# A change to a kernel

A Trainium2 kernel in Tile. Each change is traced through the code before it is run; then its result is given, and at the end why.

## The inputs

From the reference program:

~~~python
D_MODEL = 1024
BATCH = 1
SEQ = 256
DEPTH = 2
N_EVEN = (DEPTH + 1) // 2
N_ODD = DEPTH // 2
EPS = 1e-6
GLA_HEADS = 4
GLA_DK = 64
GLA_DV = 128
GLA_RANK = 16
GLA_TAU = 16.0
GLA_CHUNK = 64
GLA_QK = GLA_HEADS * GLA_DK
GLA_V = GLA_HEADS * GLA_DV
SWA_HEADS = 8
SWA_KV_HEADS = 2
SWA_HEAD_DIM = 64
SWA_GROUP = SWA_HEADS // SWA_KV_HEADS
WINDOW = 128
SWA_BLOCK = 128
SWA_Q = SWA_HEADS * SWA_HEAD_DIM
SWA_KV = SWA_KV_HEADS * SWA_HEAD_DIM
N_BUCKETS = 32
MAX_DISTANCE = 128
IN_SPLITS = (GLA_QK, GLA_QK, GLA_V, GLA_V, GLA_RANK, SWA_Q, SWA_KV, SWA_KV)
IN_COLS = GLA_QK + GLA_QK + GLA_V + GLA_V + GLA_RANK + SWA_Q + SWA_KV + SWA_KV
MIX_OUT = GLA_V + SWA_Q
POOL_WINDOWS = (2, 4, 8, 16)
POOL_GROUP = D_MODEL // 4
D_FF = 4 * D_MODEL
DEPTH_2 = 1
PLE_DIM = 256
MOBA_HEADS = 8
MOBA_HEAD_DIM = D_MODEL // 16
MOBA_WIDTH = MOBA_HEADS * MOBA_HEAD_DIM
MOBA_BLOCK = 256
MOBA_TOPK = 3
MOBA_Q_CHUNK = 64
RET_HEADS = 4
RET_HEAD_DIM = D_MODEL // 8
RET_CHUNK = 256
def setup_inputs(seed=0):
    out = dict(first_inputs(seed))
    for name, value in second_inputs(seed + 1).items():
        if name != "x":
            out[name + "_2"] = value
    return out
def setup_inputs(seed=0):
    import zlib
    import numpy as np
    out = dict(_drawn_inputs(seed))
    spreads = {}
    factors = {'gla_b_gate': 6.075,
     'gla_norm_w': 5.666,
     'attn_sinks': 8.0,
     'attn_norm_2': 3.161,
     'ret_norm_2': 7.448,
     'ffn_norm_2': 11.904,
     'conv_b_2': 31.371,
     'ple_norm_2': 200.0,
     'final_norm_2': 23.822,
     'p_2': 8.0,
     'w_ple_2': 8.0,
     'w_ple_gate_2': 8.0}
    for name, (base, spread) in spreads.items():
        noise = np.random.default_rng([zlib.crc32(name.encode()), seed]).standard_normal(out[name].shape)
        drawn = base * np.exp(spread * noise) if base else spread * noise
        out[name] = __import__('jax').numpy.asarray(drawn.astype(out[name].dtype))
    for name, factor in factors.items():
        out[name] = (out[name] * factor).astype(out[name].dtype)
    return out
~~~

## The kernel

This version passes the check below. Parts that the changes do not touch are left out, as marked.

~~~python
# ... lines 1 to 4 stand in the diff
from concourse import mybir
from concourse.masks import make_identity
from concourse._compat import with_exitstack
F32 = mybir.dt.float32
F32R = mybir.dt.float32r
BF16 = mybir.dt.bfloat16
I32 = mybir.dt.int32
AF = mybir.ActivationFunctionType
ALU = mybir.AluOpType
AX = mybir.AxisListType
P = 128
S = 256
D = 1024
KC = 8
UNIT = 2048
HALF = 1024
EPS = 1e-6
GN_EPS = 1e-5
WINDOWS = (2, 4, 8, 16)
NEG = -1e30
def kform(w, kper):
    k, n = w.shape
    u = k // (P * kper)
    return w.reshape(u, kper, P, n).transpose(0, 2, 1, 3).reshape(u, P, kper * n)
def bform(w, nper=2 * P):
    k, n = w.shape
    u = n // nper
    return w.reshape(k // P, P, u, nper).transpose(2, 1, 0, 3).reshape(u, P, (k // P) * nper)
def cols(v):
    return v.reshape(-1, P).T
COL = {}
def _col_layout():
    at = 0
# ... lines 38 to 46 left out
def buckets(dist):
    half = 16
# ... lines 49 to 66 left out
    sm = np.ones((P, 2 * S), np.float32)
# ... lines 68 to 77 left out
    dec = np.where(t >= 0, np.exp(log_g[None, :, None] * np.maximum(t, 0)), 0.0) * P ** -0.5
# ... lines 79 to 86 left out
def pack(inputs):
# ... lines 88 to 101 left out
    out["ada_bp"] = np.stack([a["ada_b"][1, 0][:D], a["ada_b"][1, 0][D : 2 * D]])
    cp = [cols(a["c"][0])]
    for l in range(2):
        for j in range(2):
            cp += [cols(a["norm_w"][l, j]), cols(a["ada_b"][l, j][:D]), cols(a["ada_b"][l, j][D : 2 * D])]
    cp += [cols(a["attn_norm_2"][0]), cols(a["ffn_norm_2"][0]), cols(a["ple_norm_2"][0])]
# ... lines 108 to 114 stand in the diff
        w[:, :256], w[:, 256:512], w[:, 512:1024], w[:, 1024:1536], w[:, 1536:1552], w[:, 1552:2064], w[:, 2064:2192], w[:, 2192:2320],
    )
    sqh = sq.reshape(D, 2, 4, 64).transpose(0, 2, 1, 3).reshape(D, 512)
    out["wa"] = kform(np.concatenate([gv, gg], axis=1), 2)
# ... lines 119 to 127 stand in the diff
    w = a["w_in_2"][0]
    mq, mk, mv, rq, rk, rv, rg = (w[:, i * 512 : (i + 1) * 512] for i in range(7))
    out["w_vv"] = kform(np.concatenate([mv, rv], axis=1), 2)
    out["w_qk"] = np.concatenate([bform(mq), bform(mk), bform(rq), bform(rk)], axis=0)
    out["w_rg"] = kform(rg, 4)
    out["w_out_2"] = kform(a["w_out_2"][0], 2)
# ... lines 134 to 141 left out
class Ada:
    pass
class Job:
    def __init__(self, load, parts):
        self.load, self.parts = load, list(parts)
    def fetch(self):
# ... lines 148 to 153 stand in the diff
        v = lambda t: t.rearrange("p (k n) -> p k n", k=self.per)
        self.parts = [(v(h), v(l)) for _, h, l in parts]
# ... lines 156 to 161 stand in the diff
    def __init__(self, ctx, tc, a, out):
        self.tc, self.nc, self.a, self.out = tc, tc.nc, a, out
        PS = bass.MemoryType.PSUM
        pool = lambda name, bufs=1, **k: ctx.enter_context(tc.tile_pool(name=name, bufs=bufs, **k))
        self.cp = pool("const")
        self.rawp = pool("raw", 6)
        self.wp = pool("split", 17)
        self.hp = pool("acts", 2)
        self.gp = pool("work", 14)
        self.tp = pool("small", 24)
# ... lines 172 to 178 stand in the diff
    def by_hand(self):
        return self.tc.manual_schedule(engines={mybir.EngineType.DVE, mybir.EngineType.Activation})
    def table(self, name="natural_log_exp_and_others"):
        self.tc.keep_in_program_order(self.nc.scalar.preload_act_table_set(name))
    def name(self, s):
        self.uid += 1
        return f"{s}_{self.uid}"
    def g(self, shape, name="g", dtype=F32):
        n = int(np.prod(shape[1:]))
        assert n <= (2048 if dtype == BF16 else 1024)
        t = self.gp.tile([shape[0], n], dtype, tag="g", name=self.name(name))
        if len(shape) == 2:
# ... lines 191 to 203 stand in the diff
        at, n = COL[name]
        return self.colpack[:, at : at + n] if i is None else self.colpack[:, at + i : at + i + 1]
    def row(self, tensor_ap, n, name):
        t = self.g([P, n], name) if n >= 512 else self.cp.tile([P, n], F32, name=name)
        self.dma(t, bass.AP(tensor=tensor_ap.tensor, offset=tensor_ap.offset, ap=[[0, P], [1, n]]))
        return t
    def bg(self, n=1, ahead=1):
        for _ in range(n):
            if not self.bgq:
                return
            for j in self.bgq[:ahead]:
                j.fetch()
            self.bgq[0].parts.pop(0)()
            if not self.bgq[0].parts:
                self.bgq.pop(0)
# ... lines 219 to 221 left out
    def take(self, job, ahead=1):
        while job in self.bgq:
            self.bg(1, ahead)
        return job.w
    def unit_job(self, src, k, n=UNIT):
        def load():
            job.upper, job.lower, job.w = self.unit_halves(self.fetch(src, n), k)
        def part(i):
# ... lines 230 to 235 stand in the diff
        self.nc.vector.tensor_sub(lo, src, hi.bitcast(F32))
    def fetch(self, src, n=UNIT):
        raws = [self.rawp.tile([P, HALF], F32, tag="raw", name=self.name("raw")) for _ in range(0, n, HALF)]
        for i, t in enumerate(raws):
            self.dma(t, src[:, i * HALF : i * HALF + HALF])
        return raws
    def unit_halves(self, raws, k):
        tile = lambda s: self.wp.tile([P, HALF], F32R, tag="half", name=self.name(s))
# ... lines 244 to 247 left out
    def unit(self, src, k, n=UNIT):
# ... lines 249 to 258 left out
    def aform(self, out, xT, w, tb, ks, first, last, c0=0):
        n = out.shape[-1]
        ts = slice(tb * P, tb * P + P)
        for i, (kx, kw) in enumerate(ks):
# ... lines 263 to 272 left out
        for i, (kx, kw) in enumerate(ks):
# ... lines 274 to 280 left out
    def acts(self, name="hT"):
        return (
            self.hp.tile([P, KC, S], F32R, tag="hh", name=self.name(name)),
            self.hp.tile([P, KC, S], F32R, tag="hl", name=self.name(name)),
        )
    def rsig(self, out, ms, scale, eps):
        t = self.sm(int(np.prod(out.shape[1:])), "ln")
        if len(out.shape) == 3:
            t = t.rearrange("p (a b) -> p a b", a=out.shape[1])
        self.nc.scalar.activation(t, ms, AF.Ln, bias=eps, scale=scale)
        self.nc.scalar.activation(out, t, AF.Exp, scale=-0.5)
    def squares(self, src, vector=False):
# ... lines 293 to 299 left out
    def root(self, t):
        r = self.sm(1, "r")
        self.rsig(r, t, 1.0 / D, self.eps)
        return r
    def rms(self, src, vector=False):
# ... lines 305 to 309 left out
    def chain(self, tb, xT, A, B=None, x=None, r=None, how="d"):
# ... lines 311 to 324 left out
        def turn(together=False, shared=False):
# ... lines 326 to 353 left out
    def update(self, tb, acc, G=None):
# ... lines 355 to 366 left out
        ts = [self.g([P, 512], "gy") for _ in range(2)]
# ... lines 368 to 388 left out
            def load():
                job.w = self.fetch(a["ada_ss"][l, j, kc])
# ... lines 391 to 397 left out
            def load():
                if i == 0:
                    o.acc[key] = self.ap.tile([P, D], F32, tag="acc", name=self.name("racc"))
                    nc.gpsimd.memset(o.acc[key], 0.0)
                    nc.gpsimd.dma_start(o.acc[key][0:1, :], bias)
                job.w = self.fetch(src[i])
# ... lines 404 to 435 left out
        o.acc = {}
        o.ss, o.ab = ss, ab
# ... lines 438 to 446 left out
    def finals(self, accs, xT, units, mid, end, first=True):
        ws = [u() for u, _ in units]
        while self.bgq:
            self.bg()
        for tb in range(2):
# ... lines 452 to 455 left out
    def tok_split(self, src, xT, kc0, tb, scale=None):
# ... lines 457 to 469 left out
        cp = self.cp
        self.ident = cp.tile([P, P], F32, name="ident")
# ... lines 472 to 476 left out
        self.eps = cp.tile([P, 1], F32, name="eps")
# ... lines 478 to 481 left out
        self.dma(self.crow, bass.AP(tensor=a["c"].tensor, offset=a["c"].offset, ap=[[0, P], [1, D]]))
# ... lines 483 to 485 left out
        for tb in range(2):
# ... lines 487 to 498 left out
    def scores(self, tb, q, k, bias, nsink, order, fill=0):
        nc = self.nc
        nk = P * (tb + 1)
        per = 512 // nk
        s = [self.g([P, 4, S], "sc") for _ in range(2)]
        nm = self.sm(8, "nm")
        den = self.sm(8, "den")
        for p0 in range(0, 8, per):
            hh = order[p0 : p0 + per]
# ... lines 508 to 521 left out
        if nsink is not None:
            es = self.sm(8, "es")
            nc.vector.tensor_sub(es, nm, nsink)
            nc.scalar.activation(es, es, AF.Exp)
            nc.vector.tensor_add(den, den, es)
# ... lines 527 to 538 stand in the diff
                for i in range(4):
                    nc.tensor.transpose(b[:, i], s[hg][:, i, kb * P : kb * P + P], self.ident)
                nc.scalar.copy(pT[:, kb], b)
        def products():
            o = self.bank("o").rearrange("p (h d) -> p h d", h=8)
            for p in range(8):
# ... lines 545 to 555 stand in the diff
            def load():
                job.w = [self.g([P, D], "ada") for _ in range(2)]
                for t in range(2):
                    self.dma(job.w[t], a["ada_ss"][0, 0, kc][:, t * D : t * D + D])
            job = Job(load, [lambda: None])
            return job
# ... lines 562 to 568 left out
        self.bgq = jobs
# ... lines 570 to 575 left out
        xT = self.acts("h0")
# ... lines 577 to 579 left out
        for tb in range(2):
            nc.vector.tensor_scalar_mul(xn[tb], self.x[tb], rs[tb])
        def turn(h):
            for tb in range(2):
                b = self.bank("tr")
                for i in range(4):
                    kc = 4 * h + i
                    nc.tensor.transpose(b[:, i * P : i * P + P], xn[tb][:, kc * P : kc * P + P], self.ident)
                nc.scalar.copy(xnT[h][:, :, tb * P : tb * P + P], b.rearrange("p (a b) -> p a b", a=4))
# ... lines 589 to 613 left out
        accs = self.accs()
# ... lines 615 to 623 left out
        banks = [self.bank("fm").rearrange("p (a b) -> p a b", a=2) for _ in range(4)]
        for i in range(4):
# ... lines 626 to 638 left out
            wb = weights(wbs[i], low)
# ... lines 640 to 644 left out
            if i == 2:
                o.wg = self.g([16, S], "wg")
                self.dma(o.wg, a["gla_wg"])
                o.smask = self.g([P, 512], "smask")
                self.dma(o.smask, a["smask"])
                o.cmask = self.cp.tile([P, P], I32, name="cmask")
# ... lines 651 to 864 stand in the diff
        end(accs)
    def pooling(self, ad):
        nc, a = self.nc, self.a
        o = Ada()
        pT = self.acts("pl")
        band = [self.g([P, 2, 4, P], "band"), self.g([P, 1, 4, P], "band")]
        src = a["band"].rearrange("p (b g t) -> p b g t", b=3, g=4)
# ... lines 872 to 874 left out
        def load():
            upper, lower, o.w = self.unit_halves(self.fetch(a["pool_w"]), 8)
            o.acc = self.accs()
            for f in upper:
                f()
            def rest():
                for f in lower:
                    f()
            return rest
        halves = [slice(i * 512, i * 512 + 512) for i in range(2)]
        def scaled(tb):
            h = self.g([P, D], "ht")
            ht.append(h)
            for hs in halves:
                nc.vector.tensor_mul(h[:, hs], self.x[tb][:, hs], ad.Arow[:, hs])
# ... lines 890 to 909 left out
        o.load, o.scaled, o.norm, o.pool, o.mix = load, scaled, norm, pool, mix
# ... lines 911 to 913 left out
        allk = [(k, k) for k in range(KC)]
# ... lines 915 to 926 left out
        def load():
            fetch()
            for u in range(len(srcs)):
                upper(u)
                lower(u)
        o.fetch, o.upper, o.lower = fetch, upper, lower
        def run(tb, post=None, between=None):
# ... lines 934 to 955 left out
        o.load, o.run = load, run
        return o
    def mlp(self, l, xT, en, mid, end):
        nc, a = self.nc, self.a
        allk = [(k, k) for k in range(KC)]
        E, R = self.E, self.R
# ... lines 962 to 977 left out
        accs = None
        down = lambda d: self.unit(a["w2"][l, d], 2)
        ks = [(0, 0), (1, 1)]
        for u in range(E, 16):
            post(u, first[0] if u == E else up(u))
            d = u - E
            w = down(d)
            if accs is None:
# ... lines 986 to 992 stand in the diff
    def mixer2_entry(self, xT):
        nc, a = self.nc, self.a
        o = Ada()
        def load():
            o.ws = [self.unit(a["w_vv"][u], 2) for u in range(4)]
            o.accs = self.accs()
            o.mv, o.rv = self.g([P, 2, 512], "mv"), self.g([P, 2, 512], "rv")
        def run(tb, between=None):
# ... lines 1001 to 1006 left out
        o.load, o.run = load, run
        return o
    def mixer2(self, xT, en, mid, end):
        nc, a = self.nc, self.a
        allk = [(k, k) for k in range(KC)]
        en.run(1)
        mv, rv = en.mv, en.rv
        both = self.g([P, 10, P], "alibi", BF16)
# ... lines 1015 to 1021 left out
        def project(dst, i, j, scale=1.0):
# ... lines 1023 to 1032 left out
        mT = self.acts("m2")
        half = lambda h: slice((h % 2) * 64, (h % 2) * 64 + 64)
# ... lines 1035 to 1038 left out
        order = [0, 2, 4, 6, 1, 3, 5, 7]
        def m_scores(tb):
            return self.scores(
                tb,
                lambda h, tb: mq[half(h), h // 2, tb * P : tb * P + P],
                lambda h, nk: mk[half(h), h // 2, :nk],
                alibi,
                None,
# ... lines 1047 to 1053 stand in the diff
        self.dma(dec, a["decay"].rearrange("p (h t) -> p h t", h=4))
        s0 = m_scores(0)
        project(rq, 2, 0)
        m_values(0, s0)
        s1 = m_scores(1)
# ... lines 1059 to 1064 left out
        for hg in range(2):
# ... lines 1066 to 1075 left out
        ws = [self.unit(a["w_rg"][u], 4) for u in range(2)]
        gw = self.g([P, 2, 512], "rgw")
# ... lines 1078 to 1108 left out
        accs = self.accs()
        for tb in range(2):
# ... lines 1111 to 1113 left out
    def ffn(self, xT, en, mid, end):
        nc, a = self.nc, self.a
        allk = [(k, k) for k in range(KC)]
# ... lines 1117 to 1136 left out
        E, R = 4, 4
# ... lines 1138 to 1140 left out
        accs = None
# ... lines 1142 to 1163 left out
        pT = (ph[:, 0], ph[:, 1])
        self.split(pT[0], pT[1], pr.rearrange("p (a b) -> p a b", a=2))
        out = [self.g([P, D], "ple") for _ in range(2)]
        def half(tb):
            for h in range(2):
                hs = slice(h * 512, h * 512 + 512)
                b = self.bank("ple")
                self.aform(b, pT, w, tb, [(0, 0), (1, 1)], True, True, hs.start)
                nc.scalar.copy(out[tb][:, hs], b)
        return out, half
    def run(self):
        nc, a = self.nc, self.a
        self.setup()
        ad = {(l, j): self.ada(l, j, self.r_pool if (l, j) == (1, 0) else None) for l in range(2) for j in range(2)}
        E = self.E
        def link(chain, en, fill=0):
            turn = chain(1)
            en.load()
            def between():
                turn()
                self.bg(fill, 2)
            en.run(0, between=between)
        h1 = self.acts("h1")
        e1 = self.entry([a["w1"][0, u] for u in range(E)], h1)
        def c1(tb, accs):
            self.update(tb, accs[tb], ad[0, 0].G)
            return self.chain(tb, h1, ad[0, 1].A, ad[0, 1].B, how="m")
        d = ad[1, 0]
        def end1(accs):
            fin = lambda f: Job(None, [f])
            self.bgq = (
                ad[0, 1].g_jobs()
                + d.p_jobs()
                + [fin(ad[0, 1].g_fin)]
                + d.q_jobs()
                + [fin(d.p_fin)]
                + d.g_jobs()
                + [fin(d.q_fin)]
# ... lines 1202 to 1208 stand in the diff
            pl = box["pl"] = self.pooling(d)
            with self.by_hand():
                self.update(0, accs[0], ad[0, 1].G)
                sq = self.squares(self.x[0])
                pl.scaled(0)
                r = self.root(sq)
# ... lines 1215 to 1217 left out
        def end(accs):
# ... lines 1219 to 1222 left out
            G, A, B = d.G, ad[1, 1].A, ad[1, 1].B
            with self.by_hand():
                e3.upper(0)
                mul, add = self.gated(1, accs[1], ad[0, 1].G)
# ... lines 1227 to 1268 left out
        self.bgq = ad[1, 1].g_jobs() + [Job(None, [lambda: None, ad[1, 1].g_fin])]
# ... lines 1270 to 1315 left out
                def __init__(g, tb, at, n):
                    g.tb, g.n, g.hs = tb, n, slice(at, at + n)
                    g.b = self.bank("pg")[:, :n]
                    for u in range(4):
                        self.aform(g.b, box["h6"], ws[u], tb, [(2 * u, 0), (2 * u + 1, 1)], u == 0, u == 3, at)
# ... lines 1321 to 1327 left out
                def sums(g, ss):
                    nc.scalar.activation(g.sg, self.x[g.tb][:, g.hs], AF.Square, accum_out=ss)
                def scaled(g, o):
                    x = self.x[g.tb][:, g.hs]
                    nc.vector.tensor_mul(o[:, g.hs], x, box["fin2"][:, g.hs])
# ... lines 1333 to 1394 left out
~~~

## The check

Each version is built for the chip and then run in the instruction-level simulator with its race detector on. The run must end, and the outputs must be finite and agree with the reference within bounds. A version can fail by a data race, a semaphore race, a deadlock, NaN or inf, wrong values, a read of memory that it has not written, or a refusal by the build. The simulator fills memory that was never written with NaN and refuses most reads of bytes that still belong to an earlier tile. Tile gives a tile its slot at its first write; tiles of one tag take their slots in the order in which the code first writes them, while other ready work may be reordered; a deadlock over slots is found when the kernel is built. The race detector takes semaphore waits and drains, with what follows from them, as order. Queue order serves between TensorE's matmuls and transposes, except in the row-tile case below; on another engine it does not order a compute instruction's write after an earlier compute instruction's read, whatever the distance. It also counts as data races, when nothing orders them, two engines on one PSUM bank and 32-partition quadrant, reads included; two matmuls from different row tiles of one tiling mode into one bank and quadrant; and two Pool instructions in which different Q7 cores both read or both write the same 16 partitions, the cores being counted from each operand's start partition. A wait on an engine's compute instruction covers its earlier compute instructions. Most reads of SBUF or PSUM bytes last written under another tensor's name are refused, padding included.

## Change 1, to the kernel above

~~~diff
--- before.py
+++ after.py
@@ -1,4 +1,4 @@
-from contextlib import ExitStack
+from contextlib import ExitStack, nullcontext
 import numpy as np
 import concourse.bass as bass
 import concourse.tile as tile
@@ -108,7 +108,7 @@
     cp += [cols(a["conv_w_2"][0][k]) for k in range(3)] + [cols(a["conv_b_2"][0]), cols(a["gla_b_gate"][0]), cols(a["gla_norm_w"][0])]
     out["colpack"] = np.concatenate(cp, axis=1)
     out["rowpack"] = np.concatenate(
-        [a["final_norm_w"], a["pool_scale"][0], a["final_norm_2"], a["ret_norm_2"][0], a["attn_sinks"][0], a["norm_w"][1, 0]]
+        [a["final_norm_w"], a["pool_scale"][0], a["final_norm_2"], a["ret_norm_2"][0], a["attn_sinks"][0].reshape(2, 4).T.reshape(8), a["norm_w"][1, 0]]
     )
     w = a["attn_w_in"][0]
     gq, gk, gv, gg, glr, sq, sk, sv = (
@@ -119,9 +119,11 @@
     out["wb"] = kform(np.concatenate([gq, gk, sk, sv, sqh[:, :128], glr, np.zeros((D, 112), np.float32)], axis=1), 2)
     out["wsq1"] = bform(sqh[:, 128:256], P)[0]
     out["wsq2"] = bform(sqh[:, 256:512])[0]
-    out["w_out"] = kform(a["attn_w_out"][0], 2)
+    wo = a["attn_w_out"][0]
+    wo = np.concatenate([wo[:512], wo[512:].reshape(2, 4, 64, D).transpose(1, 0, 2, 3).reshape(512, D)])
+    out["w_out"] = kform(wo, 2)
     out["gla_wg"] = a["gla_w_gate"][0]
-    out["rel_bias"] = a["rel_bias"]
+    out["rel_bias"] = a["rel_bias"].reshape(-1, 2, 4).transpose(0, 2, 1).reshape(-1, 8)
     out["pool_w"] = a["pool_w"][0].reshape(4, 2, P, 256).transpose(2, 0, 1, 3).reshape(P, UNIT)
     out["w1"] = np.stack([bform(a["mlp_w1"][l]) for l in range(2)])
     out["w2"] = np.stack([kform(a["mlp_w2"][l], 2) for l in range(2)])
@@ -148,6 +150,12 @@
         if self.load:
             self.load()
             self.load = None
+FILL = (1, 0, 1, 1, 1, 0, 4, 1, 0, 0, 2, 0, 2, 0, 2, 1, 1, 3, 0, 0, 2, 3, 2, 4, 10, 6, 0, 1, 1)
+MLP_FILL = (4, 4, 3, 4, 2, 4, 2, 4, 3, 4, 4, 5)
+LINK_FILL = 9
+AHEAD = 4
+ORDER = "gggwmgwmmmwwmmmm"
+PLAIN = (True, False)
 class Weights:
     def __init__(self, parts, k):
         self.per = k // len(parts)
@@ -156,6 +164,14 @@
     def chunk(self, k, c0, c1):
         h, l = self.parts[k // self.per]
         return h[:, k % self.per, c0:c1], l[:, k % self.per, c0:c1]
+class Sums:
+    def __init__(self, banks):
+        self.banks, self.shape = banks, (P, 512 * len(banks))
+    def __getitem__(self, at):
+        a, b, _ = at[1].indices(self.shape[1])
+        i = a // 512
+        assert b <= 512 * i + 512
+        return self.banks[i][:, a - 512 * i : b - 512 * i]
 class Net:
     E = 4
     R = 4
@@ -172,7 +188,7 @@
         self.dgp = pool("diag", 2)
         self.ap = pool("rows", 2)
         self.bgq = []
-        self.accp = pool("acc", 2, space=PS)
+        self.accp = pool("acc", 4, space=PS)
         self.wkp = pool("wk", 4, space=PS)
         self.dp = pool("dram", 1, space=bass.MemoryType.DRAM)
         self.uid = 0
@@ -191,13 +207,17 @@
             return t
         if len(shape) == 3:
             return t.rearrange("p (a b) -> p a b", a=shape[1])
+        if len(shape) == 5:
+            return t.rearrange("p (a b c d) -> p a b c d", a=shape[1], b=shape[2], c=shape[3])
         return t.rearrange("p (a b c) -> p a b c", a=shape[1], b=shape[2])
     def sm(self, n, name="s"):
         return self.tp.tile([P, 16], F32, tag="sm", name=self.name(name))[:, :n]
     def bank(self, name="bk"):
         return self.wkp.tile([P, 512], F32, tag="wk", name=self.name(name))
     def accs(self):
-        return [self.accp.tile([P, D], F32, tag="acc", name=self.name("acc")) for _ in range(2)]
+        return [Sums([self.acc_bank() for _ in range(2)]) for _ in range(2)]
+    def acc_bank(self):
+        return self.accp.tile([P, 512], F32, tag="acc", name=self.name("acc"))
     def dma(self, out, in_):
         self.nc.sync.dma_start(out, in_)
     def col(self, name, i=None):
@@ -230,6 +250,14 @@
             job.upper[i]()
             job.lower[i]()
         job = Job(load, [lambda i=i: part(i) for i in range(n // HALF)])
+        return job
+    def plain_job(self, src, k):
+        def load():
+            ts = [self.wp.tile([P, HALF], F32, tag="half", name=self.name("plain")) for _ in range(2)]
+            for i, t in enumerate(ts):
+                self.dma(t, src[:, i * HALF : i * HALF + HALF])
+            job.w = ts
+        job = Job(load, [lambda: None])
         return job
     def split(self, hi, lo, src):
         self.nc.scalar.copy(hi, src)
@@ -527,12 +555,13 @@
         rd = self.sm(8, "rd")
         nc.vector.reciprocal(rd, den)
         return s, rd
-    def values(self, tb, state, v, order):
+    def values(self, tb, state, v, order, ow):
         nc = self.nc
         s, rd = state
         pTs = []
+        both = self.g([P, 2, 1, 4, P], "pT") if tb == 0 else None
         for hg in range(2):
-            pT = self.g([P, tb + 1, 4, P], "pT")
+            pT = both[:, hg] if tb == 0 else self.g([P, 2, 4, P], "pT")
             pTs.append(pT)
             for kb in range(tb + 1):
                 b = self.bank("pt").rearrange("p (a b) -> p a b", a=4)
@@ -545,11 +574,10 @@
                 h = order[p]
                 for kb in range(tb + 1):
                     nc.tensor.matmul(o[:, h], pTs[p // 4][:, kb, p % 4], v(h, kb), start=kb == 0, stop=kb == tb)
-            ow = self.g([P, 512], "ow")
             nc.vector.tensor_mul(ow.rearrange("p (h d) -> p h d", h=8), o, rd[:, :, None].to_broadcast([P, 8, 64]))
             return ow
         return products
-    def hybrid_start(self, ad):
+    def hybrid_start(self, ad, jsq):
         nc, a = self.nc, self.a
         o = Ada()
         def ss_job(kc):
@@ -651,214 +679,331 @@
                 self.dma(o.cmask, a["cmask"])
                 o.flip = self.cp.tile([P, P], F32, name="flip")
                 self.dma(o.flip, a["flip"])
+            if i == 3:
                 o.bias = [self.g([P, 4, S], "bias") for _ in range(2)]
                 for t in range(2):
                     by_query = bass.AP(tensor=scr.tensor, offset=scr.offset + 4 * t * 384, ap=[[1, P], [384, 4], [1, S]])
                     self.dma(o.bias[t], by_query)
-            if i == 3:
-                o.gw = self.g([P, 2, 512], "gw")
-                self.table("silu_and_others")
+                o.w1 = self.take(jsq[0], 3)
+                o.gv = self.g([P, 2, 512], "gv")
                 for tb in range(2):
-                    nc.scalar.activation(o.gw[:, tb], accs[tb][:, 512:], AF.Silu)
-                self.table()
-            for f in (7, 6, 5, 4, 3, 2, 1, 0):
-                self.bform(banks[f // 2][:, f % 2], xT, wb, f * P, [(2 * i, 0), (2 * i + 1, 1)], i == 0 and f % 2 == 1, i == 3)
-                if i == 3 and f == 6:
-                    o.glr = self.cp.tile([16, S], F32, name="glr")
-                    nc.scalar.copy(o.glr, banks[3][:16, 1])
-                    o.sq = self.g([P, 4, S], "sq")
-                    nc.scalar.activation(o.sq[:, 0], banks[3][:, 0], AF.Copy, scale=0.125)
-                if i == 3 and f == 4:
-                    for t in range(2):
-                        nc.tensor.matmul(banks[3][:, t], o.wg[:, t * P : t * P + P], o.glr, start=True, stop=True)
+                    nc.vector.tensor_copy(o.gv[:, tb], accs[tb][:, :512])
+                o.w2 = self.take(jsq[1], 3)
+            with self.tc.manual_schedule(engines={mybir.EngineType.PE}) if i == 3 else nullcontext():
+                for f in (7, 6, 5, 4, 3, 2, 1, 0):
+                    self.bform(banks[f // 2][:, f % 2], xT, wb, f * P, [(2 * i, 0), (2 * i + 1, 1)], i == 0 and f % 2 == 1, i == 3)
+                    if i == 3 and f == 6:
+                        o.glr = self.cp.tile([16, S], F32, name="glr")
+                        nc.scalar.copy(o.glr, banks[3][:16, 1])
+                        o.sq = self.g([P, 4, S], "sq")
+                        nc.scalar.activation(o.sq[:, 0], banks[3][:, 0], AF.Copy, scale=0.125)
+                    if i == 3 and f == 4:
+                        for t in range(2):
+                            nc.tensor.matmul(banks[3][:, t], o.wg[:, t * P : t * P + P], o.glr, start=True, stop=True)
         nc.vector.tensor_scalar_mul(o.sink, o.sink, -1.0)
         o.xT, o.accs, o.banks = xT, accs, banks
         return o
     def hybrid(self, ad, nxt, mid, end):
         nc, a = self.nc, self.a
         jsq = [self.unit_job(a["wsq1"], KC, 1024), self.unit_job(a["wsq2"], KC)]
-        jwo = [self.unit_job(a["w_out"][u], 2) for u in range(4)]
+        jwo = [(self.plain_job if PLAIN[u // 2] else self.unit_job)(a["w_out"][u], 2) for u in range(4)]
         g, m = ad.g_jobs(), nxt.s_jobs()
-        self.bgq = jsq + g[:2] + jwo[:2] + g[2:] + jwo[2:] + m
+        its = {"g": iter(g), "w": iter(jwo), "m": iter(m)}
+        self.bgq = jsq + [next(its[c]) for c in ORDER]
         with self.tc.manual_schedule(engines={mybir.EngineType.DVE, mybir.EngineType.Activation, mybir.EngineType.SP}):
-            o = self.hybrid_start(ad)
-        xT, accs0, banks = o.xT, o.accs, o.banks
-        wg, smask, cmask, sink, flip, bias = o.wg, o.smask, o.cmask, o.sink, o.flip, o.bias
-        allk = [(k, k) for k in range(KC)]
-        sq, lg = o.sq, banks[3]
-        gw = o.gw
-        gv = self.g([P, 2, 512], "gv")
-        skT = self.g([P, 2, S], "skv")
-        az = self.g([P, 2, S], "az")
-        la = self.g([P, 2, S], "la")
-        cs = self.g([P, 2 * S], "cs")
-        k_sb = self.g([P, 2, S], "gk")
-        q_sb = self.g([P, 2, S], "gq")
-        e1, e2, e3f = (self.g([P, 2 * S], f"e{i}") for i in (1, 2, 3))
-        flat = lambda t: t.rearrange("p a b -> p (a b)")
-        chunks = lambda t: t.rearrange("p (c t) -> p c t", c=8)
-        sv = self.g([P, 2, P], "sv")
-        ke = self.g([P, 2, 2, P], "ke")
-        mT = self.acts()
-        aTs = []
-        for tb in range(2):
-            aTs.append(self.g([P, 2, 2, P], "aT"))
-            nc.gpsimd.memset(aTs[tb].rearrange("p a b c -> p (a b c)"), 0.0)
-        half = lambda h: slice((h // 4) * 64, (h // 4) * 64 + 64)
-        order = list(range(8))
-        def window(b, hh, nk, qk):
-            for i, h in enumerate(hh):
-                nc.tensor.matmul(b[:, i], *qk(h), start=i == 0, stop=False, skip_group_check=True)
-            r = bias[hh[0] // 4][:, hh[0] % 4 : hh[-1] % 4 + 1, S - nk : S]
-            nc.tensor.matmul(b, flip, r, start=False, stop=True, skip_group_check=True)
-        def win_scores(tb, fill):
-            return self.scores(
-                tb,
-                lambda h, tb: sq[half(h), h % 4, tb * P : tb * P + P],
-                lambda h, nk: skT[half(h), 0, :nk],
-                window,
-                sink,
-                order,
-                fill,
-            )
-        def win_values(tb, st):
-            return self.values(tb, st, lambda h, kb: sv[:, kb, half(h)], order)
-        qt, kt = (t.rearrange("p (a b) -> p a b", a=2) for t in (e1, e2))
-        def within(tb):
-            ts = slice(tb * P, tb * P + P)
-            for hf in range(2):
-                hp = slice(hf * 64, hf * 64 + 64)
-                b = self.bank("at")[:, :S].rearrange("p (h i) -> p h i", h=2)
-                for blk in range(2):
-                    nc.tensor.matmul(b[:, blk], kt[hp, blk, ts], qt[hp, blk, ts], start=True, stop=True)
-                nc.vector.copy_predicated(aTs[tb][:, hf], cmask[:, None, :].to_broadcast([P, 2, P]), b)
-        states = [None]
-        def state(c):
-            b = self.bank("ds")[:, :S].rearrange("p (a e) -> p a e", a=2)
-            ps = slice((c % 2) * 64, (c % 2) * 64 + 64)
-            for h in range(4):
-                hp, blk = (h % 2) * 64, h // 2
-                nc.tensor.matmul(
-                    b[hp : hp + 64, blk], ke[ps, c // 2, blk, hp : hp + 64], gv[ps, c // 2, h * P : h * P + P], start=True, stop=True
-                )
-            t = self.g([P, 2, P], "st")
-            if c == 0:
-                nc.vector.tensor_copy(t, b)
-            else:
-                for blk in range(2):
-                    nc.vector.scalar_tensor_tensor(
-                        t[:, blk], states[c][:, blk], dec[:, blk * 4 + c : blk * 4 + c + 1], b[:, blk], ALU.mult, ALU.add
+            o = self.hybrid_start(ad, jsq)
+            xT, accs0, banks = o.xT, o.accs, o.banks
+            wg, smask, cmask, sink, flip, bias = o.wg, o.smask, o.cmask, o.sink, o.flip, o.bias
+            allk = [(k, k) for k in range(KC)]
+            sq, lg = o.sq, banks[3]
+            gv, w1, w2 = o.gv, o.w1, o.w2
+            flat = lambda t: t.rearrange("p a b -> p (a b)")
+            chunks = lambda t: t.rearrange("p (c t) -> p c t", c=8)
+            def pair(name):
+                t = self.g([P, 2, 2 * S], name)
+                return t[:, 0], t[:, 1]
+            two = lambda t: t.rearrange("p (a b) -> p a b", a=2)
+            az, la = map(two, pair("al"))
+            cs, e3f = pair("ce")
+            k_sb, q_sb = map(two, pair("kq"))
+            e1, e2 = pair("ee")
+            skT, ke = pair("sk")
+            skT, ke = two(skT), ke.rearrange("p (t a f) -> p t a f", t=2, a=2)
+            small = self.g([P, 8, P], "small")
+            sv = small[:, :2]
+            states = [None] + [small[:, 2 * c + 2 : 2 * c + 4] for c in range(3)]
+            ogs, ows = pair("og"), pair("ow")
+            mT = self.acts()
+            aT_ = self.g([P, 2, 2 * S], "aT")
+            nc.gpsimd.memset(flat(aT_), 0.0)
+            aTs = [aT_[:, tb].rearrange("p (a b c) -> p a b c", a=2, b=2) for tb in range(2)]
+            half = lambda h: slice((h % 2) * 64, (h % 2) * 64 + 64)
+            class Window:
+                def __init__(w, tb):
+                    w.tb, w.nk = tb, P * (tb + 1)
+                    w.per = 512 // w.nk
+                    w.s = [self.g([P, 4, S], "sc") for _ in range(2)]
+                    w.nm, w.den = self.sm(8, "nm"), self.sm(8, "den")
+                    w.b, w.pT = {}, {}
+                def scores(w, i):
+                    ts = slice(w.tb * P, w.tb * P + P)
+                    if w.tb == 0:
+                        b = self.bank("sc")
+                    else:
+                        b = self.acc_bank()
+                    b = w.b[i] = b.rearrange("p (a b) -> p a b", a=w.per)
+                    for n in range(w.per):
+                        h = w.per * i + n
+                        nc.tensor.matmul(b[:, n], sq[half(h), h // 2, ts], skT[half(h), 0, : w.nk], start=n == 0, stop=False, skip_group_check=True)
+                    h = w.per * i
+                    r = bias[h // 4][:, h % 4 : h % 4 + w.per, S - w.nk : S]
+                    nc.tensor.matmul(b, flip, r, start=False, stop=True, skip_group_check=True)
+                def stat(w, i):
+                    m = self.sm(w.per, "m")
+                    hs = slice(w.per * i, w.per * i + w.per)
+                    nc.vector.tensor_reduce(m, w.b[i], axis=AX.X, op=ALU.max)
+                    nc.vector.scalar_tensor_tensor(w.nm[:, hs], m, -1.0, sink[:, hs], ALU.mult, ALU.min)
+                def exp(w, i):
+                    for n in range(w.per):
+                        h = w.per * i + n
+                        at = slice(h, h + 1)
+                        nc.scalar.activation(w.s[h // 4][:, h % 4, : w.nk], w.b[i][:, n], AF.Exp, bias=w.nm[:, at], accum_out=w.den[:, at])
+                def sums(w):
+                    es = self.sm(8, "es")
+                    nc.vector.tensor_sub(es, w.nm, sink)
+                    nc.scalar.activation(es, es, AF.Exp)
+                    nc.vector.tensor_add(w.den, w.den, es)
+                    w.rd = self.sm(8, "rd")
+                    nc.vector.reciprocal(w.rd, w.den)
+                def turn(w, hg, kb):
+                    b = self.bank("pt").rearrange("p (a b) -> p a b", a=4)
+                    for n in range(4):
+                        nc.tensor.transpose(b[:, n], w.s[hg][:, n, kb * P : kb * P + P], self.ident)
+                    if len(w.pT) % 2 == 0:
+                        w.t = self.g([P, 2, 4 * P], "pT")
+                    pT = w.pT[hg, kb] = w.t[:, len(w.pT) % 2].rearrange("p (a b) -> p a b", a=4)
+                    nc.scalar.copy(pT, b)
+                def values(w):
+                    o = self.bank("o").rearrange("p (h d) -> p h d", h=8)
+                    for h in range(8):
+                        for kb in range(w.tb + 1):
+                            nc.tensor.matmul(o[:, h], w.pT[h // 4, kb][:, h % 4], sv[:, kb, half(h)], start=kb == 0, stop=kb == w.tb)
+                    w.o = o
+                def scaled(w):
+                    ow = ows[w.tb].rearrange("p (h d) -> p h d", h=8)
+                    nc.vector.tensor_mul(ow, w.o, w.rd[:, :, None].to_broadcast([P, 8, 64]))
+            qt, kt = (t.rearrange("p (a b) -> p a b", a=2) for t in (e1, e2))
+            def within(tb):
+                ts = slice(tb * P, tb * P + P)
+                bs = []
+                for hf in range(2):
+                    hp = slice(hf * 64, hf * 64 + 64)
+                    b = self.bank("at")[:, :S].rearrange("p (h i) -> p h i", h=2)
+                    for blk in range(2):
+                        nc.tensor.matmul(b[:, blk], kt[hp, blk, ts], qt[hp, blk, ts], start=True, stop=True)
+                    bs.append(b)
+                for hf in range(2):
+                    nc.vector.copy_predicated(aTs[tb][:, hf], cmask[:, None, :].to_broadcast([P, 2, P]), bs[hf])
+            def state(c):
+                b = self.bank("ds")[:, :S].rearrange("p (a e) -> p a e", a=2)
+                ps = slice((c % 2) * 64, (c % 2) * 64 + 64)
+                for h in range(4):
+                    hp, blk = (h % 2) * 64, h // 2
+                    nc.tensor.matmul(
+                        b[hp : hp + 64, blk], ke[ps, c // 2, blk, hp : hp + 64], gv[ps, c // 2, h * P : h * P + P], start=True, stop=True
                     )
-            states.append(t)
-        def outputs(tb, fill):
-            aT = aTs[tb]
-            og = self.g([P, 2, 2, P], "og")
-            ss = self.sm(4, "ss").rearrange("p (a b) -> p a b", a=2)
-            cs_ = [c for c in (2 * tb, 2 * tb + 1) if c > 0]
-            os_ = []
-            for hf in range(2):
-                hp = slice(hf * 64, hf * 64 + 64)
-                o = self.bank("og")[:, :S].rearrange("p (h e) -> p h e", h=2)
-                os_.append(o)
-                for blk in range(2):
-                    h = 2 * blk + hf
-                    nc.tensor.matmul(o[:, blk], aT[:, hf, blk], gv[:, tb, h * P : h * P + P], start=True, stop=False, skip_group_check=True)
-                    for c in cs_:
-                        cp_ = slice((c % 2) * 64, (c % 2) * 64 + 64)
+                t = states[c + 1]
+                if c == 0:
+                    nc.vector.tensor_copy(t, b)
+                else:
+                    for blk in range(2):
+                        nc.vector.scalar_tensor_tensor(
+                            t[:, blk], states[c][:, blk], dec[:, blk * 4 + c : blk * 4 + c + 1], b[:, blk], ALU.mult, ALU.add
+                        )
+            class Linear:
+                def __init__(l, tb):
+                    l.tb = tb
+                    l.og = ogs[tb].rearrange("p (a b e) -> p a b e", a=2, b=2)
+                    l.ss = self.sm(4, "ss").rearrange("p (a b) -> p a b", a=2)
+                    cs_ = [c for c in (2 * tb, 2 * tb + 1) if c > 0]
+                    l.os = []
+                    for hf in range(2):
+                        hp = slice(hf * 64, hf * 64 + 64)
+                        o = self.bank("og")[:, :S].rearrange("p (h e) -> p h e", h=2)
+                        l.os.append(o)
+                        for blk in range(2):
+                            h = 2 * blk + hf
+                            nc.tensor.matmul(
+                                o[:, blk], aTs[tb][:, hf, blk], gv[:, tb, h * P : h * P + P], start=True, stop=False, skip_group_check=True
+                            )
+                            for c in cs_:
+                                cp_ = slice((c % 2) * 64, (c % 2) * 64 + 64)
+                                q = qt[hp, blk, c * 64 : c * 64 + 64]
+                                nc.tensor.matmul(o[cp_, blk], q, states[c][hp, blk], start=False, stop=c == cs_[-1], skip_group_check=True)
+                        for blk in range(2):
+                            nc.scalar.activation(l.og[:, blk, hf], o[:, blk], AF.Square, accum_out=l.ss[:, blk, hf : hf + 1])
+                def root(l):
+                    l.r = self.sm(4, "r").rearrange("p (a b) -> p a b", a=2)
+                    self.rsig(l.r, l.ss, 1.0 / P, self.eps)
+                def gated(l):
+                    g4 = gw[:, l.tb].rearrange("p (a b e) -> p a b e", a=2, b=2)
+                    for hf in range(2):
+                        for blk in range(2):
+                            nc.vector.scalar_tensor_tensor(
+                                l.og[:, blk, hf], l.os[hf][:, blk], l.r[:, blk, hf : hf + 1], g4[:, blk, hf], ALU.mult, ALU.mult
+                            )
+            ws = []
+            plain = [self.g([P, 4, S], "mT") if p else None for p in PLAIN]
+            def product(tb, u):
+                if tb == 0:
+                    ws.append(self.take(jwo[u], AHEAD))
+                if plain[u // 2] is None:
+                    self.aform(accs[tb], mT, ws[u], tb, [(2 * u, 0), (2 * u + 1, 1)], u == 0, u == 3)
+                    return
+                for k in range(2):
+                    kx = 2 * u + k
+                    l = plain[u // 2][:, kx % 4, tb * P : tb * P + P]
+                    for c in range(0, D, 512):
                         nc.tensor.matmul(
-                            o[cp_, blk], qt[hp, blk, c * 64 : c * 64 + 64], states[c][hp, blk], start=False, stop=c == cs_[-1], skip_group_check=True
+                            accs[tb][:, c : c + 512], l, ws[u][k][:, c : c + 512], start=kx == 0, stop=kx == 7, skip_group_check=True
                         )
-                for blk in range(2):
-                    nc.scalar.activation(og[:, blk, hf], o[:, blk], AF.Square, accum_out=ss[:, blk, hf : hf + 1])
-            self.bg(fill, 3)
-            r = self.sm(4, "r").rearrange("p (a b) -> p a b", a=2)
-            self.rsig(r, ss, 1.0 / P, self.eps)
-            g4 = gw[:, tb].rearrange("p (a b e) -> p a b e", a=2, b=2)
-            for hf in range(2):
-                for blk in range(2):
-                    nc.vector.scalar_tensor_tensor(
-                        og[:, blk, hf], os_[hf][:, blk], r[:, blk, hf : hf + 1], g4[:, blk, hf], ALU.mult, ALU.mult
-                    )
-            return og.rearrange("p a b e -> p (a b e)")
-        ws = []
-        def product(tb, u):
-            if tb == 0:
-                ws.append(self.take(jwo[u], 3))
-            self.aform(accs[tb], mT, ws[u], tb, [(2 * u, 0), (2 * u + 1, 1)], u == 0, u == 3)
-        with self.by_hand():
-            w1 = self.take(jsq[0], 3)
-            for tb in range(2):
-                nc.vector.tensor_copy(gv[:, tb], accs0[tb][:, :512])
-            w2 = self.take(jsq[1], 3)
+            def turned(src, i, tb, scale=1.0):
+                if plain[i] is None:
+                    self.tok_split(src, mT, 4 * i, tb, None if i else scale)
+                    return
+                b = self.bank("mt").rearrange("p (a b) -> p a b", a=4)
+                for f in range(4):
+                    nc.tensor.transpose(b[:, f], src[:, f * P : f * P + P], self.ident)
+                nc.scalar.activation(plain[i][:, :, tb * P : tb * P + P], b, AF.Identity, scale=scale)
+            fill = iter(FILL)
+            bg = lambda: self.bg(next(fill, 0), AHEAD)
+            hand = ExitStack()
+            hand.enter_context(self.tc.manual_schedule(engines={mybir.EngineType.PE}))
+            nc.scalar.copy(skT, banks[2])
             for b in range(2):
                 nc.scalar.activation(az[:, b], lg[:, b], AF.Abs, bias=self.col("bg", b))
+            for b in range(2):
                 nc.vector.tensor_scalar(la[:, b], lg[:, b], self.col("bg", b), 0.0, op0=ALU.add, op1=ALU.min)
             nc.scalar.activation(az, az, AF.Exp, scale=-1.0)
             nc.scalar.activation(az, az, AF.Ln, bias=1.0)
-            nc.scalar.copy(skT, banks[2])
-            nc.scalar.copy(k_sb, banks[1])
-            self.bg(1, 3)
+            bg()
             nc.vector.tensor_sub(la, la, az)
             nc.vector.tensor_tensor_scan(cs, smask, flat(la), 0.0, ALU.mult, ALU.add)
+            bg()
+            nc.scalar.copy(k_sb, banks[1])
             nc.scalar.activation(q_sb, banks[0], AF.Copy, scale=0.125)
-            b = self.bank("sq")
+            b = self.acc_bank()
             self.bform(b[:, :S], xT, w1, 0, allk, True, True)
-            b2 = self.bank("sq").rearrange("p (a b) -> p a b", a=2)
-            for f in range(2):
-                self.bform(b2[:, f], xT, w2, f * P, allk, True, True)
             nc.vector.tensor_sub(chunks(e3f), chunks(cs)[:, :, 63:64].to_broadcast([P, 8, 64]), chunks(cs))
+            bg()
             nc.scalar.activation(e2, cs, AF.Exp, scale=-1.0 / 16)
             nc.scalar.activation(e1, cs, AF.Exp, scale=1.0 / 16)
+            nc.scalar.activation(sq[:, 1], b[:, :S], AF.Copy, scale=0.125)
             nc.scalar.activation(e3f, e3f, AF.Exp, scale=1.0 / 16)
             dec = self.sm(8, "dec")
             nc.scalar.activation(dec, chunks(cs)[:, :, 63], AF.Exp, scale=1.0 / 16)
-            self.bg(1, 3)
+            gw = self.g([P, 2, 512], "gw")
+            self.table("silu_and_others")
+            for tb in range(2):
+                nc.scalar.activation(gw[:, tb], accs0[tb][:, 512:], AF.Silu)
+            self.table()
             nc.vector.tensor_mul(e2, e2, flat(k_sb))
             nc.vector.tensor_mul(e1, e1, flat(q_sb))
             nc.vector.tensor_mul(e3f, e3f, flat(k_sb))
-            nc.scalar.activation(sq[:, 1], b[:, :S], AF.Copy, scale=0.125)
-            self.bg(2, 3)
+            bg()
+            wins = [Window(0), Window(1)]
             b = self.bank("sv")
             for tb in range(2):
                 nc.tensor.transpose(b[:, tb * P : tb * P + P], skT[:, 1, tb * P : tb * P + P], self.ident)
             nc.scalar.copy(sv, b[:, :S].rearrange("p (a b) -> p a b", a=2))
-            nc.scalar.activation(sq[:, 2:4], b2, AF.Copy, scale=0.125)
+            wins[0].scores(0)
+            wins[0].stat(0)
+            bg()
+            wins[0].exp(0)
             within(0)
+            bg()
+            wins[1].scores(0)
+            wins[1].stat(0)
+            bg()
+            wins[1].exp(0)
             b = self.bank("ke").rearrange("p (t a f) -> p t a f", t=2, a=2)
             for tb in range(2):
                 for blk in range(2):
                     nc.tensor.transpose(b[:, tb, blk], e3f[:, blk * S + tb * P : blk * S + tb * P + P], self.ident)
             nc.scalar.copy(ke, b)
-            s0 = win_scores(0, 1)
             within(1)
-            for c in range(3):
-                state(c)
-                self.bg(1, 3)
-            ow0 = win_values(0, s0)
-            s1 = win_scores(1, 1)
+            bg()
+            wins[1].scores(1)
+            wins[1].stat(1)
+            bg()
+            wins[1].exp(1)
+            state(0)
+            bg()
+            for f in range(2):
+                b = self.bank("sq")
+                self.bform(b[:, :S], xT, w2, f * P, allk, True, True)
+                nc.scalar.activation(sq[:, 2 + f], b[:, :S], AF.Copy, scale=0.125)
+                state(1 + f)
+                bg()
+            wins[0].scores(1)
+            wins[0].stat(1)
+            bg()
+            wins[0].exp(1)
+            wins[0].turn(0, 0)
+            wins[1].turn(0, 0)
+            wins[1].turn(0, 1)
+            wins[1].scores(2)
+            wins[1].stat(2)
+            bg()
+            wins[0].sums()
+            bg()
+            wins[1].exp(2)
+            lin = [Linear(0)]
+            lin[0].root()
+            lin[0].gated()
+            bg()
+            wins[0].turn(1, 0)
+            wins[0].values()
+            wins[0].scaled()
+            bg()
+            wins[1].scores(3)
+            wins[1].stat(3)
+            bg()
+            turned(ogs[0], 0, 0, self.col("gnw"))
+            bg()
+            wins[1].exp(3)
+            wins[1].sums()
+            bg()
             accs = self.accs()
-            og0 = outputs(0, 1)
-            self.bg(1, 3)
-            ow0 = ow0()
-            self.tok_split(og0, mT, 0, 0, self.col("gnw"))
-            self.bg(1, 3)
-            self.tok_split(ow0, mT, 4, 0)
+            turned(ows[0], 1, 0)
+            bg()
             product(0, 0)
-            og1 = outputs(1, 2)
-            self.bg(2, 3)
+            bg()
+            wins[1].turn(1, 0)
+            wins[1].turn(1, 1)
+            lin.append(Linear(1))
+            lin[1].root()
+            lin[1].gated()
+            bg()
             product(0, 1)
-            ow1 = win_values(1, s1)
-            self.bg(2, 3)
+            bg()
+            wins[1].values()
+            wins[1].scaled()
+            bg()
             product(0, 2)
-            self.tok_split(og1, mT, 0, 1, self.col("gnw"))
-            self.bg(2, 3)
-            ow1 = ow1()
+            bg()
+            turned(ogs[1], 0, 1, self.col("gnw"))
+            bg()
             product(0, 3)
-            self.tok_split(ow1, mT, 4, 1)
-            self.bg(2, 3)
-            while self.bgq:
-                self.bg(1, 3)
+            bg()
+            turned(ows[1], 1, 1)
+            bg()
+            while g[-1] in self.bgq:
+                self.bg(1, AHEAD)
             ad.g_fin()
+            hand.close()
+        while self.bgq:
+            self.bg(1, AHEAD)
         mid(accs)
         for u in range(4):
             product(1, u)
@@ -986,7 +1131,7 @@
                 accs = self.accs()
             for tb in range(2):
                 self.aform(accs[tb], sT[d], w, tb, ks, d == 0, False)
-            self.bg(3 + d % 2 if l == 0 else 4)
+            self.bg(MLP_FILL[d] if l == 0 else 4)
         n0 = 16 - R
         units = [(lambda d=d: down(d), ks) for d in range(n0, 16)]
         self.finals(accs, lambda i: sT[n0 + i], units, lambda: mid(accs), lambda: end(accs), first=False)
@@ -1047,7 +1192,8 @@
                 order,
             )
         def m_values(tb, st):
-            ow = self.values(tb, st, lambda h, kb: mv[:, kb, h * 64 : h * 64 + 64], order)()
+            ow = self.g([P, 512], "ow")
+            self.values(tb, st, lambda h, kb: mv[:, kb, h * 64 : h * 64 + 64], order, ow)()
             self.tok_split(ow, mT, 0, tb)
         rq, rk = self.g([P, 4, S], "rq"), self.g([P, 4, S], "rk")
         dec = self.g([P, 4, S], "dec")
@@ -1202,7 +1348,7 @@
                 + ad[1, 1].s_jobs()
                 + [fin(d.g_fin)]
             )
-            link(lambda tb: c1(tb, accs), e1, 6)
+            link(lambda tb: c1(tb, accs), e1, LINK_FILL)
         self.hybrid(ad[0, 0], ad[0, 1], lambda accs: c1(0, accs)(), end1)
         box = {}
         def mid(accs):
~~~

### Trace

1. Hunks in diff order.
- Import `nullcontext`.
- Sinks, `w_out` rows 512 and up, and `rel_bias` columns are permuted to a new head order.
- Constants `FILL`, `MLP_FILL`, `LINK_FILL`, `AHEAD`, `ORDER`, `PLAIN`.
- `Sums` wraps two one-bank tiles. `accp` goes from 2 tiles of 2 banks to 4 tiles of 1 bank.
- `g` gains 5-D shapes. `acc_bank` and `plain_job` (F32 tiles, tag `half`) are new.
- `values` shares one `pT` tile at tb 0 and takes `ow` from the caller.
- `hybrid_start` moves the bias loads to i == 3 and copies `gv` there. The Silu moves out.
- `hybrid` is rewritten: `Window`, `Linear`, paired `g` tiles, PE order by hand, `half(h)` on `h % 2`, acc banks used as scratch.
- `mlp`, `mixer2` and `link` get new fills and a caller-side `ow`.

2. Head permutation. `reshape(2, 4).T.reshape(8)` puts old head `(h%2)*4 + h//2` at new index h. `sqh` column block j holds `[kv0 head j | kv1 head j]`, so `sq[half(h), h // 2]` is old head `(h%2)*4 + h//2`. `skT[half(h), 0]` and `sv[:, kb, half(h)]` pick kv head `h % 2`. `rel_bias` and `wo[512:]` use the same map. The values are consistent.

3. `Sums` indexing. `accs[tb][:, :512]` gives a = 0, bank 0. `[:, 512:]` gives a = 512, bank 1, slice 0:512. PSUM use stays 4 + 4 = 8 banks. How `update` and `aform` slice the accumulators is in lines left out.

4. Acc slots. `accs0` holds all four when `hybrid_start` ends.
- The `gv` copies free the two bank-0 tiles.
- `b = self.acc_bank()` for `w1` takes one and frees it after the `sq[:, 1]` copy.
- The Silu frees the two bank-1 tiles.
- `wins[1].scores(0..3)` take one each and free it at `exp(i)`.
- `accs` is first written at `product(0, 0)`, after `wins[1].exp(3)`.

No slot waits on later work here.

5. Job queue. `ORDER` has 16 letters: 4 g, 4 w, 8 m. The lengths of `g_jobs` and `s_jobs` are set in lines left out. `take(jwo[u])` drains the queue until the job is done, so `job.w` exists. In `product`, the plain path reads `ws[u][k]` with shape [P, 1024], where `kform(wo, 2)` holds chunk k. `plain[0][:, kx % 4]` is written by `turned(ogs[0], 0, 0, ...)` before `product(0, 0)`, and for tb 1 before `product(1, u)`. `start=kx == 0` is issued once per bank.

6. Score matmuls in the passing code. `half` was `(h // 4) * 64`. At tb 0 the groups were heads 0-3 and 4-7, and at tb 1 they were pairs inside those. All score matmuls into one bank therefore read one partition range. `mixer2` uses `h % 2` but keeps `order = [0, 2, 4, 6, 1, 3, 5, 7]`, which again keeps a bank to one range.

7. Score matmuls after the change. Do two row tiles now write one bank? First call, `wins[0].scores(0)`: nk = 128, per = 4, one `self.bank("sc")` seen as [P, 4, 128]. The line is `nc.tensor.matmul(b[:, n], sq[half(h), h // 2, ts], skT[half(h), 0, : w.nk], ...)`.
- n = 0, h = 0: operands on partitions 0:64, output columns 0:128.
- n = 1, h = 1: operands on partitions 64:128, output columns 128:256.
- n = 2, h = 2: partitions 0:64, columns 256:384.
- n = 3, h = 3: partitions 64:128, columns 384:512.

Each has K = 64 and M = 128, so all four share one tiling mode and write all four quadrants of the same bank. The Trainium skill, "TensorE: Matmul & The Clock Gate", states that the row tile follows from where the operands start in SBUF, so n = 0 and n = 1 are row tiles 0 and 64.

8. What orders n = 0 against n = 1? They write disjoint columns of one tile. Between two TensorE instructions Tile gives queue order only, and the check does not accept that across row tiles of one tiling mode in one bank and quadrant. `manual_schedule` on PE fixes the order of issue and adds no completion wait. The waits of n = 1 are on `sq[:, 0]` and `skT`, both written by ScalarE before n = 0 and so saying nothing of its completion. No other engine touches the bank between the two. The Trainium skill, "PSUM — Partial Sum Buffer", states that different row tiles cannot access one bank at once and that software must synchronise them. The pair is unordered, which the check counts as a data race.

9. Middle and last trips. `wins[1].scores(0)`: nk = 256, per = 2, heads 0 and 1 in one acc bank, row tiles 0 and 64. `wins[1].scores(3)`: heads 6 and 7, the same pair of row tiles. All six `scores` calls carry the conflict.

10. Other matmul groups.
- `within`: one bank per `hf`, one row tile each.
- `state(c)`: `ps` is fixed per bank and only the column tile varies.
- `Linear`: one bank per `hf`, and its K = 64 matmuls all use the same `hp`.
- `Window.values`: K = 128, with each head's kb group closed before the next `start`.

None of these mixes row tiles of one mode.

11. `pT` pairing in `turn`. In `pT = w.pT[hg, kb] = w.t[:, len(w.pT) % 2]...` the right side is evaluated before the store. The first call has length 0, makes a new tile and takes half 0. The second takes half 1. `wins[1]` uses two tiles for four turns, each written before `values`.

12. First writes. `small[:, :2]` is written by the `sv` copy. `states[c + 1]` is `small[:, 2c+2 : 2c+4]`, ending at 8. `aT_` is memset whole before `copy_predicated`. `sq[:, 1]` precedes `scores(0)` (heads 0-3), and `sq[:, 2:4]` precedes `wins[0].scores(1)`. `den`, `nm` and `s` are filled per head before `sums` and `turn`.

13. Slots of tag `g` (14 buffers), which could end the build before any run.
- Near `wins[1].exp(0)`: wg and smask are done. Live are bias×2, sq, gv, ce, ee, sk, aT, gw, small, `wins[0].s[0]` and `wins[1].s[0]`, 12 in all. al and kq have been read out.
- At the turns: ce and sq's partner tiles drop, while s[1]×2 and pT×2 arrive. Live are bias[1], sq, gv, ee, sk, aT, gw, small, s[1]×2 and pT×2, plus og. That is 13, with the s[0] tiles freed by their transposes.
- ow and `plain[0]` come after `wins[0].s[1]` and its pT are released. `mT` is in another pool.

The count is tight but fits on printed lines. Background jobs use pools whose loads are partly left out, so that total cannot be formed.

14. Weighing. Values, first writes and acc slots close. A slot deadlock at build remains possible through unprinted jobs, but no printed line shows it. The row-tile conflict of steps 7 to 9 does not depend on the schedule and is first met at `wins[0].scores(0)`, n = 0 against n = 1. The forecast is a data race on that PSUM bank.

Verdict before the run: it fails with a data race (chance of passing: 6 in 100).

### Result

The version failed with a data race.

~~~text
PsumBankConflict: PSUM bank conflict (core 0): PE WRITE(sc_163_838) and the earlier PE WRITE(sc_163_838) both use PSUM bank 7, partitions 0-31, and nothing orders them: the earlier instruction is PE instruction #334 and engine PE is only synchronized with PE instructions through #292. PSUM collision: two Tensor Engine matmuls from different row tiles (stationary operands at SBUF partitions 0 and 64, tiling mode 64x128) write the same PSUM bank quadrant (partitions 0-127 and 0-127) without ordering. The PE array runs different row tiles of one tiling mode concurrently; on trn2 this is NRT error 1004 (PSUM_COLLISION) at 4 or more fp32 columns per matmul and silently wrong sums at 1-2 columns.
Prior Instruction I-839 :  PE Matmult wait:S[DVE_49]>=75 out=[dt.float32@sc_163_838_set:[[512, 128], [1, 128]]] in=[dt.float32@sk_137_749_set:[[1024, 64], [1, 128]], dt.float32@sq_132_703_set:[[1024, 64], [1, 128]]] start_tensor_calc=True stop_tensor_calc=False tile_size=(64, 128) tile_position=(0, 0) 
Current Instruction I-840 :  PE Matmult out=[dt.float32@sc_163_838_set+128:[[512, 128], [1, 128]]] in=[dt.float32@sk_137_749_set+65536:[[1024, 64], [1, 128]], dt.float32@sq_132_703_set+65536:[[1024, 64], [1, 128]]] start_tensor_calc=False stop_tensor_calc=False tile_size=(64, 128) tile_position=(64, 0) 
~~~

## Trying a fix

Steps 7 to 9 found this fault. I-839 and I-840 are n = 0 and n = 1 of `wins[0].scores(0)`, tile positions (0, 0) and (64, 0), both into bank 7 through `sc_163_838`. A repair must give each score bank one row range while heads 0-3 still need only `sq[:, 0:2]`.

~~~diff
--- before.py
+++ after.py
@@ -109,5 +109,5 @@
     out["colpack"] = np.concatenate(cp, axis=1)
     out["rowpack"] = np.concatenate(
-        [a["final_norm_w"], a["pool_scale"][0], a["final_norm_2"], a["ret_norm_2"][0], a["attn_sinks"][0].reshape(2, 4).T.reshape(8), a["norm_w"][1, 0]]
+        [a["final_norm_w"], a["pool_scale"][0], a["final_norm_2"], a["ret_norm_2"][0], a["attn_sinks"][0].reshape(2, 2, 2).transpose(1, 0, 2).reshape(8), a["norm_w"][1, 0]]
     )
     w = a["attn_w_in"][0]
@@ -121,8 +121,8 @@
     out["wsq2"] = bform(sqh[:, 256:512])[0]
     wo = a["attn_w_out"][0]
-    wo = np.concatenate([wo[:512], wo[512:].reshape(2, 4, 64, D).transpose(1, 0, 2, 3).reshape(512, D)])
+    wo = np.concatenate([wo[:512], wo[512:].reshape(2, 2, P, D).transpose(1, 0, 2, 3).reshape(512, D)])
     out["w_out"] = kform(wo, 2)
     out["gla_wg"] = a["gla_w_gate"][0]
-    out["rel_bias"] = a["rel_bias"].reshape(-1, 2, 4).transpose(0, 2, 1).reshape(-1, 8)
+    out["rel_bias"] = a["rel_bias"].reshape(-1, 2, 2, 2).transpose(0, 2, 1, 3).reshape(-1, 8)
     out["pool_w"] = a["pool_w"][0].reshape(4, 2, P, 256).transpose(2, 0, 1, 3).reshape(P, UNIT)
     out["w1"] = np.stack([bform(a["mlp_w1"][l]) for l in range(2)])
@@ -738,9 +738,9 @@
             nc.gpsimd.memset(flat(aT_), 0.0)
             aTs = [aT_[:, tb].rearrange("p (a b c) -> p a b c", a=2, b=2) for tb in range(2)]
-            half = lambda h: slice((h % 2) * 64, (h % 2) * 64 + 64)
+            half = lambda h: slice((h // 2 % 2) * 64, (h // 2 % 2) * 64 + 64)
             class Window:
                 def __init__(w, tb):
                     w.tb, w.nk = tb, P * (tb + 1)
-                    w.per = 512 // w.nk
+                    w.per = 2
                     w.s = [self.g([P, 4, S], "sc") for _ in range(2)]
                     w.nm, w.den = self.sm(8, "nm"), self.sm(8, "den")
@@ -752,8 +752,9 @@
                     else:
                         b = self.acc_bank()
-                    b = w.b[i] = b.rearrange("p (a b) -> p a b", a=w.per)
+                    b = w.b[i] = b[:, : w.per * w.nk].rearrange("p (a b) -> p a b", a=w.per)
                     for n in range(w.per):
                         h = w.per * i + n
-                        nc.tensor.matmul(b[:, n], sq[half(h), h // 2, ts], skT[half(h), 0, : w.nk], start=n == 0, stop=False, skip_group_check=True)
+                        q = sq[half(h), 2 * (h // 4) + h % 2, ts]
+                        nc.tensor.matmul(b[:, n], q, skT[half(h), 0, : w.nk], start=n == 0, stop=False, skip_group_check=True)
                     h = w.per * i
                     r = bias[h // 4][:, h % 4 : h % 4 + w.per, S - w.nk : S]
@@ -917,8 +918,10 @@
                 nc.tensor.transpose(b[:, tb * P : tb * P + P], skT[:, 1, tb * P : tb * P + P], self.ident)
             nc.scalar.copy(sv, b[:, :S].rearrange("p (a b) -> p a b", a=2))
-            wins[0].scores(0)
-            wins[0].stat(0)
-            bg()
-            wins[0].exp(0)
+            for i in (0, 1):
+                wins[0].scores(i)
+                wins[0].stat(i)
+            bg()
+            for i in (0, 1):
+                wins[0].exp(i)
             within(0)
             bg()
@@ -946,8 +949,10 @@
                 state(1 + f)
                 bg()
-            wins[0].scores(1)
-            wins[0].stat(1)
-            bg()
-            wins[0].exp(1)
+            for i in (2, 3):
+                wins[0].scores(i)
+                wins[0].stat(i)
+            bg()
+            for i in (2, 3):
+                wins[0].exp(i)
             wins[0].turn(0, 0)
             wins[1].turn(0, 0)
~~~

New head h now reads `half` (h // 2) % 2 and `sq` column 2 * (h // 4) + h % 2, so each bank holds two heads of one range; sinks, bias and `w_out` rows follow the same map. Token block 0 now holds two of the four `wk` banks across a `bg()` call instead of one, and takes two more small tiles. Background jobs in left-out lines may crowd those banks, or a later fault may show; passing is likelier. Chance of passing: 77 in 100.

The patched version passed the check.

The pass bears out the cause: with two heads of one range per bank, the unordered pair is gone. The patch cures the fault by the grouping of heads, not by a wait between the two matmuls, and the early scores still need only `sq[:, 0:2]`. The word "must" in the plan was too strong: a wait between matmuls of different row tiles would also have ordered them. It gives up the four-head banks of token block 0, which now takes four score groups instead of two. No hunk was tested alone, and the patched version was not run on a chip.

## Why change 1 failed

The Trainium skill, "PSUM — Partial Sum Buffer", gives the rule, as the message does: different row tiles of one tiling mode must not write one bank and quadrant unordered. The message reports error 1004 from 4 fp32 columns up. These matmuls write 128, so by that account a chip would raise the error too (not run). Before the change, `(h // 4) * 64` kept each bank's heads on one partition range.

The trace in hindsight. The forecast was right. Steps 7 and 8 decided it, naming the pair that the message prints.

Step 8 has one false phrase: "The waits of n = 1 are on `sq[:, 0]` and `skT`". I-840 has no wait; the one printed wait, `S[DVE_49]>=75`, is on I-839. The conclusion stands.

Step 4 is false where it says that `accs0` holds all four slots when `hybrid_start` ends. The `gv` copies stand inside `hybrid_start`, under `if i == 3`, so only the two bank-1 tiles are still to be read then. Step 13 is false where it says that "sq's partner tiles" drop: `sq` is a tile of its own and stays live, and its lists differ by ce, bias[0] and the s[0] tiles going. Neither slip changes the forecast.

The counts hold: 4, 4 and 8 letters in step 5, six calls in step 9, 12 and 13 tiles in step 13. Steps 3, 5 and 13 rested partly on left-out lines. The version was built and run, which settles the slot-deadlock doubt of steps 13 and 14. The five later conflicts of step 9 are not named in the message. The patched version passed, so no second fault showed behind the first.

To carry over. When a change alters the partitions at which matmul operands start or the grouping of matmuls into PSUM banks, list the operand start partition and the output quadrants of every matmul into each bank. Matmuls from different row tiles of one tiling mode, such as those that start at 0 and at 64 here, need separate banks, separate quadrants of a bank, or a wait or an explicit drain between them.
